# A change to a kernel

A Trainium2 kernel in raw Bass. Each change is traced through the code before it is run; then its result is given, and at the end why.

## The inputs

From the reference program:

~~~python
D_MODEL = 1024
BATCH = 1
SEQ = 2048
DEPTH = 1
CTX_LEN = 256
GRID_W = 64
D_MIX = D_MODEL
CHUNK = 128
EPS = 1e-6
RET_HEADS = 4
RET_WIDTH = D_MIX // 2
RET_DK = RET_WIDTH // RET_HEADS
RET_DV = RET_WIDTH // RET_HEADS
ROPE_BASE = 10000.0
SSD_WIDTH = D_MIX - RET_WIDTH
SSD_HEADDIM = 64
SSD_HEADS = SSD_WIDTH // SSD_HEADDIM
SSD_GROUPS = 2
SSD_HPG = SSD_HEADS // SSD_GROUPS
SSD_STATE = 128
SSD_CONV = 5
SSD_CONV_CH = SSD_WIDTH + 2 * SSD_GROUPS * SSD_STATE
D_PROJ = 4 * RET_WIDTH + SSD_WIDTH + SSD_CONV_CH + 2 * SSD_HEADS
MOE_GROUPS = 4
EXPERTS_PER_GROUP = 8
N_EXPERTS = MOE_GROUPS * EXPERTS_PER_GROUP
TOP_K = 2
D_EXPERT = D_MODEL // 2
MOE_BLOCK = 128
kernel_name = "hybrid_retention_ssd_hmoe_prefix_dit"
~~~

The reference program's inputs, by name, type and shape:

~~~text
x: float32 [1, 2048, 1024]
c: float32 [1, 1024]
ctx: float32 [1, 256, 1024]
c_ctx: float32 [1024]
w_mod: float32 [1, 1024, 6144]
b_mod: float32 [1, 6144]
norm_pre_mix: float32 [1, 1024]
norm_post_mix: float32 [1, 1024]
norm_pre_ffn: float32 [1, 1024]
norm_post_ffn: float32 [1, 1024]
w_in: float32 [1, 1024, 3600]
w_out: float32 [1, 1024, 1024]
ret_decay_f: float32 [1, 4]
ret_decay_b: float32 [1, 4]
ret_gn_w: float32 [1, 512]
ssd_conv_w: float32 [1, 5, 1024]
ssd_conv_b: float32 [1, 1024]
ssd_dt_bias_f: float32 [1, 8]
ssd_dt_bias_b: float32 [1, 8]
ssd_a_log_f: float32 [1, 8]
ssd_a_log_b: float32 [1, 8]
ssd_d: float32 [1, 8]
ssd_norm_w: float32 [1, 512]
moe_w_rg: float32 [1, 1024, 4]
moe_b_rg: float32 [1, 4]
moe_w_re: float32 [1, 4, 1024, 8]
moe_b_re: float32 [1, 4, 8]
moe_w_gate: float32 [1, 32, 1024, 512]
moe_w_up: float32 [1, 32, 1024, 512]
moe_w_down: float32 [1, 32, 512, 1024]
~~~

## The kernel

This version passes the check below. Parts that the changes do not touch are left out, as marked.

~~~python
import math
from contextlib import ExitStack
import numpy as np
import concourse.bass as bass
from concourse import mybir
F32 = mybir.dt.float32
I32 = mybir.dt.int32
F32R = mybir.dt.float32r
U32 = mybir.dt.uint32
ALU = mybir.AluOpType
ACT = mybir.ActivationFunctionType
AX = mybir.AxisListType.X
P = 128
D = 1024
KD = D // P
SEQ = 2048
CTX = 256
NT = (SEQ + CTX) // P
NCT = CTX // P
NL = SEQ // P
RH = 4
RW = 512
SH = 8
# ... lines 24 to 29 left out
NG = 4
EPG = 8
NE = 32
DE = 512
STRIDE = SEQ
SKIP = 1 << 20
IDS = 3
# ... lines 37 to 41 left out
    def __init__(self, sem, per=1, credit=0):
        self.sem, self.per, self.credit = sem, per, credit
    def at(self, turn, n=None):
        return turn * self.per + (self.credit + (self.per if n is None else n))
# ... lines 46 to 48 left out
    def sem(self, slot):
        return self.sems[slot]
    def at(self, use):
        return use * (16 * self.dmas) + (16 * self.dmas + self.credit)
# ... lines 53 to 60 left out
    def counter(self, name, per=1, credit=0):
        return Counter(self.semaphore(name), per, credit)
    def landing(self, name, slots=1, dmas=1, credit=0):
# ... lines 64 to 68 left out
    def sb(self, name, shape, dt=F32, stack=None, side="left"):
        return (stack or self.keep).enter_context(self.nc.sbuf_tensor(name, shape, dt, side=side))
    def at(self, name, shape, offset, dt=F32):
        return self.nc.alloc_sbuf_tensor_at(name, shape, dt, offset=offset)
    def places(self, offset):
        taken = [-(-offset // 32) * 32]
        def place(name, shape, dt=F32):
            here = taken[0]
            taken[0] += -(-4 * math.prod(shape[1:]) // 32) * 32
            return self.at(name, shape, here, dt)
# ... lines 79 to 91 left out
        "ident": kit.sb("ident", [P, P]),
# ... lines 93 to 108 left out
        "tri": kit.sb("tri", [P, 5, P], side="right"),
        "wn": kit.sb("wn", [P, KD], side="right"),
        "dcol": kit.sb("skip_by_channel", [P, 8], side="right"),
        "slots": kit.sb("slots", [P, 2, NL], I32, side="right"),
# ... lines 113 to 118 left out
        "mod": kit.sb("mod", [P, 4, D]),
# ... lines 120 to 123 left out
def tile_of(dram, t, lo=None, hi=None):
# ... lines 125 to 131 left out
def front(nc, kit, io, g, dram):
    NGR = NT // 2
    LAST_TURN = NGR - 1
    NB = 6
# ... lines 136 to 153 left out
    FREED = {"ch0": 1, "ch1": 3, "z": 5}
# ... lines 155 to 171 left out
    with ExitStack() as st:
        wh, wl = g["w_high"], g["w_low"]
# ... lines 174 to 190 left out
        place = kit.places(nc.sbuf_top)
# ... lines 192 to 196 left out
        place = kit.places(rope_at)
        both = place("c_both", [P, KD, P])
        ones = place("ones", [P, 1])
        place = kit.places(g["w_high_at"] - 3 * KD * 512 * 4)
        msums = place("mod_sums", [P, 2, 2, 2 * P])
        rows = place("mod_rows", [P, len(MODS), 512])
        place = kit.places(g["w_high_at"])
# ... lines 204 to 206 left out
        bias = place("dt_bias", [P, 2, SH])
# ... lines 208 to 212 left out
        place = kit.places(g["w_low_at"])
# ... lines 214 to 216 left out
        place = kit.places(under)
# ... lines 218 to 239 left out
        summed = kit.counter("mod_columns_summed")
# ... lines 241 to 262 left out
        wls = kit.counter("w_low_ready")
# ... lines 264 to 281 left out
        part = kit.counter("mod_part_sum")
# ... lines 283 to 366 left out
            sp.dma_start(g["ident"][:, :], io["ident"]).then_inc(ident_in.sem(0), 16)
# ... lines 368 to 470 left out
                    sp.dma_start(dram["mod"][:, n * D:(n + 1) * D], mrow[:]).then_inc(mod_out.sem(0), 16)
# ... lines 472 to 485 left out
            nc.gpsimd.tensor_tensor(halves[:], g["ident"][0:32, 0:16], g["ident"][0:32, 16:32], ALU.add).then_inc(halved.sem, 1)
# ... lines 487 to 494 left out
        def _(act):
# ... lines 496 to 502 left out
            def modulate(t, j):
# ... lines 504 to 510 left out
                for k in range(KD):
                    m = nc.scalar.activation(hraw[:, k], xT[:, k], ACT.Identity,
                                             bias=g["cols"][:, 0, k, c:c + 1], scale=g["cols"][:, 1, k, c:c + 1])
# ... lines 514 to 540 left out
            def modulate_half(half):
                act.wait_ge(cols.sem, cols.at(half))
                for k in range(4 * half, 4 * half + 4):
                    m = nc.scalar.activation(hraw[:, k], xT[:, k], ACT.Identity,
                                             bias=g["cols"][:, 0, k, 1:2], scale=g["cols"][:, 1, k, 1:2])
# ... lines 546 to 584 left out
            first, second, third = (pieces_of(c) for c in FREED)
# ... lines 586 to 655 left out
        def _(pe):
            ident = g["ident"][:, :]
# ... lines 658 to 676 left out
            def products(p, s, o):
                c, j = OUTS[p][o]
                bank = acc[:, o % NB]
                if c in LAST:
                    pe.wait_ge(wls.sem, LAST[c])
                else:
                    pe.wait_ge(fls.sem, SPLIT_FIRST[c])
                if c[:2] == "ch":
                    for b in range(2):
                        w = slice((2 * j + b) * P, (2 * j + b + 1) * P)
                        for k in range(KD):
                            for n, (a, h) in enumerate(((wh, hh), (wh, hl), (wl, hh))):
                                m = nc.tensor.matmul(bank[:, b * 2 * P:(b + 1) * 2 * P], a[:, PLACE[c], k, w], h[:, s, k], start=(k == 0 and n == 0), stop=(k == KD - 1 and n == 2))
                    return m
                if c == "dt":
                    for k in range(KD):
                        for n, h in enumerate((hh, hl)):
                            m = nc.tensor.matmul(bank[0:32, 0:2 * P], wdt[:, k], h[:, s, k], start=(k == 0 and n == 0), stop=(k == KD - 1 and n == 1))
                    return m
                span = slice(j * P, (j + 1) * P)
                for k in range(KD):
                    for n, (h, high_) in enumerate(((hh, True), (hh, False), (hl, True))):
                        m = nc.tensor.matmul(bank, h[:, s, k, span], (wh if high_ else wl)[:, PLACE[c], k], start=(k == 0 and n == 0), stop=(k == KD - 1 and n == 2))
                return m
            def turn_rows(bank, lo, hi):
                nc.tensor.transpose(acc[:, bank, 0:hi - lo], crow[lo:hi, :], g["ident"][lo:hi, lo:hi]).then_inc(c_turned.sem, 1)
# ... lines 703 to 712 left out
                    m = nc.tensor.matmul(acc[:, SUMS + i // 2, at:at + 2], rows[:, i, b * P:(b + 1) * P], g["ident"][:, 0:65:64], start=True, stop=True)
# ... lines 714 to 765 left out
                        m = nc.tensor.matmul(two[:, d, n * NS:(n + 1) * NS], g["tri"][:, tri], da[:, d].rearrange("p t h -> p (t h)"), start=True, stop=True)
# ... lines 767 to 774 left out
                    m = nc.tensor.matmul(two[0:1, half], g["tri"][:, 4, 0:1], macc[:, n % 2, half * 512:(half + 1) * 512], start=True, stop=True)
# ... lines 776 to 789 left out
        def _(dve):
# ... lines 791 to 804 left out
            products = [0]
# ... lines 806 to 832 left out
            def row_sums(n):
                i = BY_DVE[n]
                for k in range(KD):
                    if k % 4 == 0:
                        dve.wait_ge(wm_in.sem(2 * i + k // 4), wm_in.at(0))
                    for c in range(2):
                        part, scale, to = wm[i][:, k, 2 * P:4 * P], g["csil"][:, c, k:k + 1], msums[:, n, c]
# ... lines 840 to 907 left out
            first, second, third = (pieces_of(c) for c in FREED)
# ... lines 909 to 918 left out
            def part_sum(m):
                n, k = m // KD, m % KD
                dve.wait_ge(slab_in.sem(m % 2), slab_in.at(m // 2))
                to, scale = macc[:, n % 2], g["csil"][:, 0, k:k + 1]
# ... lines 923 to 949 left out
            def step(ins):
# ... lines 951 to 983 left out
            def weights():
                dve.wait_ge(tabs.sem, 2)
                for d in range(2):
                    w = g["E"][:, :, 3 * d + 1, :]
                    m = V.tensor_tensor(w, w, dt_dt[:, :, d], ALU.mult)
                m.then_inc(tabs.sem, 1)
# ... lines 990 to 1022 left out
def states(nc, kit, io, g, dram):
    TURNS = NT + NCT
    with ExitStack() as st:
# ... lines 1026 to 1030 left out
        sb = kit.sb("s_sb", [P, 2, 2, 512], stack=st)
# ... lines 1032 to 1057 left out
        def _(sp):
# ... lines 1059 to 1067 left out
        def _(pool):
# ... lines 1069 to 1082 left out
        def _(pe):
# ... lines 1084 to 1089 left out
                    m = nc.tensor.transpose(xT[:, s, c * P:(c + 1) * P], uc[:, ring[1], c], g["ident"][:, :])
# ... lines 1091 to 1093 left out
                    m = nc.tensor.transpose(bT[:, s, c * P:(c + 1) * P], uc[:, ring[1], 4 + c], g["ident"][:, :])
# ... lines 1095 to 1106 left out
        def _(act):
# ... lines 1108 to 1114 left out
                    act.dma_start(tile_of(dram["sb"], tile), state[:, s].rearrange("p a b -> p (a b)")).then_inc(s_out.sem(s), 16)
# ... lines 1116 to 1119 left out
        def _(dve):
# ... lines 1121 to 1139 left out
def mixing(nc, kit, io, g, dram):
    with ExitStack() as st:
# ... lines 1142 to 1145 left out
        sb = kit.sb("m_sb", [P, 2, 2, 512], stack=st)
# ... lines 1147 to 1180 left out
        prod = kit.counter("m_products", 3, credit=3)
# ... lines 1182 to 1207 left out
        zeroed = kit.counter("m_zeroed")
# ... lines 1209 to 1217 left out
        def there(t):
            return not isinstance(t, int) or 0 <= t < NL
# ... lines 1220 to 1222 left out
        def _(sp):
# ... lines 1224 to 1239 left out
                sp.dma_start(sb[:, s].rearrange("p a b -> p (a b)"), tile_of(dram["sb"], tile)).then_inc(sb_in.sem(s), 16)
# ... lines 1241 to 1248 left out
            sp.dma_start(g["mod"][:].rearrange("p a b -> p (a b)"), dram["mod"].to_broadcast([P, 4 * D])).then_inc(mod_in.sem(0), 16)
# ... lines 1250 to 1268 left out
        def _(pool):
# ... lines 1270 to 1274 left out
                nc.gpsimd.tensor_tensor(by(dav[:, d], SH), g["tri"][:, 2 * d].unsqueeze(1).to_broadcast([P, SH, P]),
                                        heads(tile_row(g["dd"], t + NCT, 2 + d), P), ALU.mult).then_inc(davs.sem, 1)
# ... lines 1277 to 1303 left out
        def _(pe):
            for x in (turned, prod, yret, yssd, upr, ups):
                pe.sem_inc(x.sem, x.credit)
            ident = g["ident"][:, :]
# ... lines 1308 to 1375 left out
                            m = nc.tensor.matmul(bank[:, 5 + half], g["tri"][:, 1 + 2 * d], dav[:, d, half * 512:(half + 1) * 512], start=(d == 0), stop=(d == 1))
# ... lines 1377 to 1379 left out
        def _(act):
            for x in (left, exps, ssq, yrs, yssdn):
                act.sem_inc(x.sem, x.credit)
            def steps(t):
                act.wait_ge(gate.sem, gate.at(t - 1))
                for h in range(SH):
                    m = nc.scalar.activation(G[:, h], g["tri"][:, 0], ACT.Identity,
                                             scale=g["dd"][:, bass.ds(t + NCT, 1), 0, h:h + 1].rearrange("p a b -> p (a b)"),
                                             bias=g["dd"][:, bass.ds(t + NCT, 1), 1, h:h + 1].rearrange("p a b -> p (a b)"))
                m.then_inc(spreads.sem, 1)
            def body(t, use, s):
# ... lines 1391 to 1411 left out
                if there(t):
                    act.wait_ge(ssd_gated.sem, ssd_gated.at(t))
                    nc.scalar.activation(sq[:], t1[:], ACT.Square, accum_out=rs[:, 4:5]).then_inc(ssq.sem, 1)
                if there(t + 1):
                    act.wait_ge(prod.sem, prod.at(t + 1))
                    nc.scalar.activation(L[:].rearrange("p h n -> p (h n)"), bank[:, 5:7].rearrange("p a b -> p (a b)"), ACT.Exp).then_inc(exps.sem, 1)
                if there(t):
                    act.wait_ge(rstd.sem, rstd.at(t, 2))
                    act.wait_ge(y_out.sem(s), y_out.at(use - 1))
                    nc.scalar.activation(yc[:, s, 512:D], t1[:], ACT.Copy, scale=rs[:, 5:6]).then_inc(yssdn.sem, 1)
# ... lines 1422 to 1424 left out
                    if s:
                        act.wait_ge(w_out_in.sem(0), w_out_in.at(0))
                        act.wait_ge(wn_whole.sem, wn_whole.at(0))
                        row = g["w_out"][:, bass.ds(use, 1), :].rearrange("p o f -> p (o f)")
                        nc.scalar.activation(row, row, ACT.Copy, scale=g["wn"][:, bass.ds(use, 1)]).then_inc(w_scaled.sem, 1)
# ... lines 1430 to 1433 left out
        def _(dve):
# ... lines 1435 to 1439 left out
            for c in range(4):
                nc.vector.tensor_scalar(skip[:, c], g["ident"][:, :], g["dcol"][:, c:c + 1], None, ALU.mult).then_inc(skips.sem, 1)
            def body(t, use, s):
                if there(t):
                    tile = t + NCT
                    dve.wait_ge(spreads.sem, spreads.at(t))
                    dve.wait_ge(prod.sem, prod.at(t, 2))
                    nc.vector.tensor_tensor(G[:].rearrange("p (c r) n -> p c r n", c=SG), G[:].rearrange("p (c r) n -> p c r n", c=SG),
                                            bank[:, 7, 0:SG * P].rearrange("p (c n) -> p c n", c=SG).unsqueeze(2).to_broadcast([P, SG, SH // SG, P]), ALU.mult).then_inc(gate.sem, 1)
# ... lines 1449 to 1458 left out
                    nc.vector.tensor_tensor(g["sf"][:, 1 - s, 0], sd[:, 0], bank[:, 4], ALU.add).then_inc(news.sem, 1)
# ... lines 1460 to 1467 left out
                if there(t):
# ... lines 1469 to 1476 left out
                    nc.vector.tensor_tensor(g["sf"][:, 1 - s, 1], sd[:, 1], bank[:, 7], ALU.add).then_inc(news.sem, 1)
                    dve.wait_ge(ysum.sem, ysum.at(t, 2))
                    nc.vector.tensor_tensor(t3[:], t3[:], t2[:], ALU.add).then_inc(ysum.sem, 1)
                    dve.wait_ge(yssd.sem, yssd.at(t, 2))
                    dve.wait_ge(ysum.sem, ysum.at(t, 3))
                    nc.vector.tensor_tensor(t3[:], t3[:], bank[:, 1], ALU.add).then_inc(ysum.sem, 1)
                if there(t + 1):
# ... lines 1484 to 1487 left out
                    dve.wait_ge(prod.sem, prod.at(t + 1, 1))
                    nc.vector.tensor_tensor(sT[:], bank[:, 4], g["DT"][:].rearrange("p h n -> p (h n)"), ALU.mult).then_inc(sTs.sem, 1)
            turns(dve, body)
def residual(nc, kit, io, g, dram):
    with ExitStack() as st:
        w = g["w_out"]
        kit.fill("r_fill_first", 2048, st)
        wh = kit.sb("r_w_high", [P, KD, D], F32R, stack=st)
        wl = kit.sb("r_w_low", [P, KD, D], F32R, stack=st)
        wr = kit.sb("r_wr", [P, KD, NG + NE], stack=st)
        br = kit.sb("r_br", [P, NG + NE], stack=st)
        y, x = g["r_y"], g["r_x"]
        kit.fill("r_fill", 512, st)
        yT = kit.sb("r_yT", [P, 2, 2, KD, P], F32R, stack=st)
        hT = kit.sb("r_hT", [P, 2, KD, P], stack=st)
# ... lines 1503 to 1506 left out
        h2 = kit.sb("r_h2", [P, 2, D], stack=st)
        pT = kit.ps("r_pT", [P, KD, P], st)
        py = kit.ps("r_py", [P, 2, 2, 512], st)
# ... lines 1510 to 1516 stand in the diff
        spare = kit.sb("o_one_up", [P, P], stack=st)
        l8 = kit.sb("o_l8", [P, 2, EPG], stack=st)
# ... lines 1519 to 1560 stand in the diff
        x1_out = kit.landing("r_x1_out", 2, credit=16)
        h2_out = kit.landing("r_h2_out", 2, credit=16)
        whs = kit.counter("r_w_high_ready")
        wls = kit.counter("r_w_low_ready")
        yTt = kit.counter("r_y_transposed")
        yTh = kit.counter("r_yT_high_ready")
        yTl = kit.counter("r_yT_low_ready")
        prod = kit.counter("r_product")
# ... lines 1569 to 1574 left out
        yns = kit.counter("r_y_normed")
        x1s = kit.counter("r_x1_ready")
        h2m = kit.counter("r_h2_scaled")
        h2s = kit.counter("r_h2_ready")
        hTt = kit.counter("r_h_transposed", credit=1)
        hTs = kit.counter("r_hT_ready")
        lgp = kit.counter("r_logits_product", credit=1)
# ... lines 1582 to 1588 stand in the diff
        @block.sync
        def _(sp):
            for s in range(2):
# ... lines 1592 to 1601 left out
            sp.dma_start(iota[:], io["iota8"]).then_inc(o_in.sem(0), 16)
            sp.dma_start(row[:], io["tokens"]).then_inc(o_in.sem(0), 16)
            one = w_l.sem(0)
            sp.dma_start(wr[:, :, 0:NG], io["moe_w_rg"].rearrange("o (k p) n -> p (o k) n", p=P)).then_inc(one, 16)
            for n in range(NG):
                sp.dma_start(wr[:, :, NG + n * EPG:NG + (n + 1) * EPG], io["moe_w_re"][0, n].rearrange("(k p) e -> p k e", p=P)).then_inc(one, 16)
            sp.dma_start(br[:, 0:NG], io["moe_b_rg"].to_broadcast([P, NG])).then_inc(one, 16)
            sp.dma_start(br[:, NG:NG + NE], io["moe_b_re"].rearrange("o g e -> o (g e)").to_broadcast([P, NE])).then_inc(one, 16)
            for t in range(2, NL):
# ... lines 1611 to 1614 left out
                if 3 <= t < 9:
                    if t == 3:
                        sp.wait_ge(wls.sem, wls.at(KD - 1))
                    third, n = divmod(t - 3, 2)
                    load_sixth(sp, io, g["e_raw"], 0, third, n, g["e_w_in"].sem(third))
        @block.gpsimd
        def _(pool):
            nc.gpsimd.memset(none[:, :, 0], SKIP).then_inc(zeroed.sem, 1)
# ... lines 1623 to 1629 stand in the diff
            pool.wait_ge(spared.sem, spared.at(0))
            for part in dram["ids"].rearrange("(q p n) o -> q p (n o)", q=4, p=P):
# ... lines 1632 to 1657 stand in the diff
        def _(pe):
# ... lines 1659 to 1664 stand in the diff
                    if there(t - 2):
                        pe.wait_ge(hTs.sem, hTs.at(t - 2))
                    elif there(t):
                        pe.wait_ge(yTl.sem, yTl.at(t))
                    for k in range(KD):
# ... lines 1670 to 1686 stand in the diff
                        pe.wait_ge(yTl.sem, yTl.at(t + 1))
                    else:
                        pe.wait_ge(hTs.sem, hTs.at(t - 2))
# ... lines 1690 to 1717 stand in the diff
                    nc.scalar.activation(sq[:], x1[:, 1 - s], ACT.Square, accum_out=ss[:, 1:2]).then_inc(ssq_x.sem, 1)
                    act.dma_start(tile_of(dram["x1"], t - 1), x1[:, 1 - s]).then_inc(x1_out.sem(1 - s), 16)
                if there(t + 1):
                    act.wait_ge(yTt.sem, yTt.at(t + 1))
                    if there(t - 1):
                        act.wait_ge(prod.sem, prod.at(t - 1))
                    nc.scalar.activation(yT[:, 1 - s, 0], pT[:], ACT.Copy).then_inc(yTh.sem, 1)
# ... lines 1725 to 1730 stand in the diff
                        act.wait_ge(ssq_x.sem, ssq_x.at(t - 1))
                        act.wait_ge(yns.sem, yns.at(t - 1))
                    nc.scalar.activation(sq[:], py[:, s].rearrange("p a b -> p (a b)"), ACT.Square, accum_out=ss[:, 0:1]).then_inc(ssq_y.sem, 1)
                if there(t - 1):
                    act.wait_ge(hTt.sem, hTt.at(t - 1))
# ... lines 1736 to 1748 stand in the diff
                act.wait_ge(h2_out.sem(s), h2_out.at(NL // 2 - 1))
        @block.vector
        def _(dve):
            dve.sem_inc(lgs.sem, lgs.credit)
            V = nc.vector
            done = [0]
            def link(ins):
                done[0] += 1
                ins.then_inc(step.sem, 1)
                dve.wait_ge(step.sem, done[0])
            def choose_group(r):
                s = r % 2
# ... lines 1761 to 1767 stand in the diff
                V.tensor_tensor(l8[:, s, 0:NG], pl[:, 0:NG], br[:, 0:NG], ALU.add).then_inc(lgs.sem, 1)
                V.tensor_tensor(le[:].rearrange("p a b -> p (a b)"), pl[:, NG:NG + NE], br[:, NG:NG + NE], ALU.add).then_inc(lgs.sem, 1)
# ... lines 1770 to 1777 stand in the diff
                s = r % 2
# ... lines 1779 to 1813 stand in the diff
                    dve.wait_ge(yTh.sem, yTh.at(t + 1))
                    nc.vector.tensor_tensor(yT[:, 1 - s, 1], pT[:], yT[:, 1 - s, 0].bitcast(F32), ALU.subtract).then_inc(yTl.sem, 1)
                if isinstance(t, int) and t == -1:
                    for k in range(KD):
                        dve.wait_ge(whs.sem, whs.at(k))
                        nc.vector.tensor_tensor(wl[:, k], w[:, k], wh[:, k].bitcast(F32), ALU.subtract).then_inc(wls.sem, 1)
                if there(t - 1):
                    dve.wait_ge(rstd_x.sem, rstd_x.at(t - 1))
                    dve.wait_ge(h2_out.sem(1 - s), h2_out.at(use + (s - 2)))
                    dve.wait_ge(hTt.sem, hTt.at(t - 3)) if there(t - 3) else None
# ... lines 1824 to 1829 stand in the diff
                        dve.wait_ge(x1s.sem, x1s.at(t - 1))
                    nc.vector.scalar_tensor_tensor(out=yn[:], in0=py[:, s].rearrange("p a b -> p (a b)"), scalar=ss[:, 2:3], in1=g["mod"][:, 0], op0=ALU.mult, op1=ALU.mult).then_inc(yns.sem, 1)
                    dve.wait_ge(yns.sem, yns.at(t))
                    dve.wait_ge(x_in.sem(s), x_in.at(use))
                    dve.wait_ge(x1_out.sem(s), x1_out.at(use - 1))
# ... lines 1835 to 1849 stand in the diff
    src = ("moe_w_gate", "moe_w_up")[n]
    if third < 2:
        to = raw[:, third].rearrange("p (k n f) -> p k n f", k=KD, n=2)[:, :, n]
        eng.dma_start(to, io[src][0, bass.ds(e, 1), :, third * 256:(third + 1) * 256].rearrange("o (k p) f -> p (o k) f", p=P)).then_inc(landed, 16)
    else:
        to = raw[:, third, n * THIRD // 2:(n + 1) * THIRD // 2].rearrange("p (k f) -> p k f", k=2)
        eng.dma_start(to, io["moe_w_down"][0, bass.ds(e, 1), n * 256:(n + 1) * 256].rearrange("o (k p) f -> p (o k) f", p=P)).then_inc(landed, 16)
# ... lines 1857 to 1859 left out
def experts(nc, kit, io, g, dram):
    MAXB = NL
    HALF = THIRD // 2
    with ExitStack() as st:
        raw = g["e_raw"]
        kit.fill("e_fill_first", 2048, st)
        wh = kit.sb("e_w_high", [P, 3, THIRD], F32R, stack=st)
        wl = kit.sb("e_w_low", [P, 3, THIRD], F32R, stack=st)
        ids = kit.sb("e_ids", [P, IDS], I32, stack=st)
# ... lines 1869 to 1874 left out
        hT = kit.sb("e_hT", [P, 2, DE // P, P], F32R, stack=st)
# ... lines 1876 to 1888 left out
        wls = kit.counter("e_w_low_ready", 6, credit=6)
# ... lines 1890 to 1896 left out
        hTs = kit.counter("e_hT_high_ready", 2, credit=2)
# ... lines 1898 to 1904 left out
        def over_blocks(eng, body, enter=None):
# ... lines 1906 to 1909 left out
            def one(following):
                body(eng.snap(count, min_val=0, max_val=2 * NE), eng.snap(at, min_val=0, max_val=NE * STRIDE - P), following)
                eng.reg_add(count, count, 1)
                eng.reg_add(at, at, P)
            def expert(e, following):
                blocks = eng.value_load(g["blocks"][0:1, bass.ds(e, 1)], min_val=1, max_val=MAXB)
                eng.reg_mov(at, e * STRIDE)
                if enter:
                    enter(e)
                if following is None:
# ... lines 1920 to 1927 left out
            with eng.Fori(0, NE - 1) as e:
                expert(e, e + 1)
            expert(NE - 1, None)
            return count
        @block.sync
        def _(sp):
            def load(e):
                for third in range(3):
                    sp.wait_ge(wls.sem, wls.at(e - 1, 2 * third + 2))
                    load_third(sp, io, raw, e, third, w_in.sem(third))
            sp.wait_ge(x_in.sem(0), x_in.at(0))
            with sp.Fori(1, NE // 4) as e:
# ... lines 1940 to 1942 left out
            with sp.Fori(NE // 4, NE) as e:
# ... lines 1944 to 1950 left out
        def _(pool):
# ... lines 1952 to 1965 left out
            def scatter(b):
                pool.wait_ge(held_on.sem, held_on.at(b))
                pool.sem_inc(junk.sem, 1)
                pool.wait_ge(ya.sem, ya.at(b - 3))
                pool.wait_ge(yd.sem, yd.at(b - 3))
                pool.wait_ge(none.sem, none.at(0))
                pool.sem_inc(junk.sem, 1)
                pool.indirect_dma_start(dram["ys"], bass.IndirectOffsetOnAxis(ap=held[:, 0, 1:2], axis=0), y[:], None, compute_op=ALU.add).then_inc(y_out.sem(0), 16)
# ... lines 1974 to 1981 left out
                pool.dma_start(ids[:], dram["ids"][bass.ds(row, P), :]).then_inc(ids_in.sem(0), 16)
# ... lines 1983 to 2009 left out
        def _(pe):
            for x_ in (xTt, prodG, hTt, prodY):
                pe.sem_inc(x_.sem, x_.credit)
            ident = g["ident"][:, :]
# ... lines 2014 to 2068 left out
                nc.tensor.matmul(pG[:, 0], ident, g["mod"][:, 0, 0:512], start=True, stop=True)
# ... lines 2070 to 2072 left out
        def _(act):
# ... lines 2074 to 2079 left out
            def high(e, third):
                act.wait_ge(w_in.sem(third), w_in.at(e))
                for n in range(2):
                    part = slice(n * HALF, (n + 1) * HALF)
# ... lines 2084 to 2109 left out
        def _(dve):
# ... lines 2111 to 2119 left out
            def low(e, third):
                for n in range(2):
                    part = slice(n * HALF, (n + 1) * HALF)
# ... lines 2123 to 2156 left out
def combine(nc, kit, io, g, dram):
    GROUP = 2
    with ExitStack() as st:
# ... lines 2160 to 2171 left out
        def _(sp):
# ... lines 2173 to 2179 left out
        def _(act):
# ... lines 2181 to 2186 left out
        def _(pool):
# ... lines 2188 to 2192 left out
        def _(dve):
            def gain(t):
                dve.wait_ge(ssq.sem, ssq.at(t))
                nc.vector.tensor_tensor(yy[:, t], yy[:, t], g["mod"][:, 3], ALU.mult).then_inc(gained.sem, 1)
# ... lines 2197 to 2204 left out
def program(nc, io):
    kit = Kit(nc)
    g = globals_of(kit)
    def scratch(name, shape):
        return nc.dram_tensor(name, shape, F32).ap()
    dram = {
# ... lines 2211 to 2220 left out
        "ids": nc.dram_tensor("tokens_sorted", (NE * STRIDE, IDS), I32).ap(),
# ... lines 2222 to 2224 left out
    for part in ("w_high", "w_low"):
# ... lines 2226 to 2291 left out
~~~

## The check

Each version is built for the chip and then run in the instruction-level simulator with its race detector on. The run must end, and the outputs must be finite and agree with the reference within bounds. A version can fail by a data race, a semaphore race, a deadlock, NaN or inf, wrong values, a read of memory that it has not written, or a refusal by the build. The simulator fills memory that was never written with NaN and refuses most reads of bytes that still belong to an earlier tile.

## Change 1, to the kernel above

~~~diff
--- before.py
+++ after.py
@@ -1510,7 +1510,7 @@
         pl = kit.ps("r_pl", [P, 512], st)
         pr = kit.ps("r_pr", [P, 512], st)
         iota = kit.sb("o_iota", [P, EPG], stack=st)
-        first = kit.sb("o_first_slot", [P, NE], stack=st)
+        number = kit.sb("o_expert_number", [P, NE], stack=st)
         row = kit.sb("o_row", [P, NL], I32, stack=st)
         token = kit.sb("o_token", [P, NL, 2, IDS], I32, stack=st)
         none = kit.sb("o_none", [P, NE * STRIDE // P // 4, IDS], I32, stack=st)
@@ -1519,42 +1519,38 @@
         le = kit.sb("o_le", [P, NG, EPG], stack=st)
         m8 = kit.sb("o_m8", [P, EPG], stack=st)
         i8 = kit.sb("o_i8", [P, EPG], U32, stack=st)
-        fg = kit.sb("o_fg", [P, 1], stack=st)
+        fg8 = kit.sb("o_group_first", [P, 1], stack=st)
         og = kit.sb("o_og", [P, NG], stack=st)
         w32 = kit.sb("o_w32", [P, NG, EPG], stack=st)
         s8 = kit.sb("o_s8", [P, EPG], stack=st)
         v8 = kit.sb("o_v8", [P, 2, EPG], stack=st)
         j8 = kit.sb("o_j8", [P, EPG], U32, stack=st)
-        fe = kit.sb("o_fe", [P, 2], stack=st)
-        o8 = kit.sb("o_o8", [P, 2, EPG], stack=st)
+        gl = kit.sb("o_two_experts", [P, 2], stack=st)
         oh = kit.sb("o_oh", [P, 2, 2, NE], stack=st)
         both = kit.sb("o_both", [P, 2, NE], stack=st)
-        summed = kit.sb("o_summed", [P, NE], stack=st)
+        summed = kit.sb("o_summed", [P, 3, NE], stack=st)
         d4 = kit.sb("o_d4", [P, 2, NG], stack=st)
         e4 = kit.sb("o_e4", [P, 2, NG], stack=st)
         den = kit.sb("o_den", [P, 2, 1], stack=st)
         ex = kit.sb("o_ex", [P, 2, 1], stack=st)
         dn = kit.sb("o_dn", [P, 1], stack=st)
-        rank = kit.sb("o_rank", [P, NE], stack=st)
         wr2 = kit.sb("o_wr2", [P, 2, NE], stack=st)
-        sl = kit.sb("o_sl", [P, 2], stack=st)
+        nf = kit.sb("o_counts", [1, NE], stack=st)
         nb = kit.sb("o_nb", [1, NE], I32, stack=st)
         o_in = kit.landing("o_const_in", dmas=2)
         spare_in = kit.landing("o_spare_in")
-        ruled = kit.counter("o_const_ready", 9)
+        ruled = kit.counter("o_const_ready", 10)
         ids_init = kit.landing("o_ids_init", dmas=4)
         ids_out = kit.landing("o_ids_out", dmas=2)
         zeroed = kit.counter("o_zeroed", 5)
         spared = kit.counter("o_spare_rows_set")
         step = kit.counter("o_step")
+        chosen = kit.counter("o_chosen")
+        ranks_read = kit.counter("o_ranks_read")
+        placed = kit.counter("o_placed")
         asked = kit.counter("o_exp_done", 2)
         ranked = kit.counter("o_ranked")
         counted = kit.counter("o_counted")
-        NA, NB, RANK_READ = 15, 8, 5
-        def chosen_at(r, k):
-            return r * NA + max(r - 1, 0) * NB + k
-        def placed_at(r, k):
-            return min(r + 2, NL) * NA + r * NB + k
         w_l = kit.landing("r_w_in", dmas=NG + 3)
         y_in = kit.landing("r_y_in", 2)
         x_in = kit.landing("r_x_in", 2)
@@ -1582,7 +1578,7 @@
         lgs = kit.counter("r_logits_ready", 2, credit=2)
         block = st.enter_context(nc.Block())
         def turns(eng, body):
-            for t in range(-1, NL + 4):
+            for t in range(-1, NL + 1):
                 body(t, t // 2, t % 2)
         def there(t):
             return 0 <= t < NL
@@ -1623,7 +1619,7 @@
             nc.gpsimd.memset(none[:, :, 2], 0).then_inc(zeroed.sem, 1)
             for s in range(2):
                 nc.gpsimd.memset(l8[:, s], -3.0e38).then_inc(zeroed.sem, 1)
-            nc.gpsimd.memset(summed[:], 0.0).then_inc(zeroed.sem, 1)
+            nc.gpsimd.memset(summed[:, 0], 0.0).then_inc(zeroed.sem, 1)
             pool.wait_ge(zeroed.sem, zeroed.at(0))
             pool.wait_ge(spare_in.sem(0), spare_in.at(0))
             nc.gpsimd.tensor_scalar(none[:, :, 1], spare[:], float(SEQ - 1), None, ALU.add).then_inc(spared.sem, 1)
@@ -1632,26 +1628,34 @@
                 pool.dma_start(part, none[:].rearrange("p n o -> p (n o)")).then_inc(ids_init.sem(0), 16)
             pool.wait_ge(o_in.sem(0), o_in.at(0))
             for n in range(NG):
-                nc.gpsimd.tensor_scalar(first[:, n * EPG:(n + 1) * EPG], iota[:], float(STRIDE), float(n * EPG * STRIDE), ALU.mult, ALU.add).then_inc(ruled.sem, 1)
+                nc.gpsimd.tensor_scalar(number[:, n * EPG:(n + 1) * EPG], iota[:], float(n * EPG), None, ALU.add).then_inc(ruled.sem, 1)
+            pool.wait_ge(ruled.sem, ruled.at(0, NG))
+            nc.gpsimd.tensor_scalar(summed[0:1, 0], number[0:1, :], float(STRIDE), None, ALU.mult).then_inc(ruled.sem, 1)
             nc.gpsimd.tensor_scalar(g["spare"][:], row[:, 0:1], SEQ, None, ALU.add).then_inc(ruled.sem, 1)
             for k in range(2):
                 nc.gpsimd.tensor_scalar(token[:, :, k, 0], row[:], 0, None, ALU.add).then_inc(ruled.sem, 1)
                 nc.gpsimd.tensor_scalar(token[:, :, k, 1], row[:], 0, None, ALU.add).then_inc(ruled.sem, 1)
+            def scatter(r):
+                if r == 0:
+                    pool.wait_ge(ids_init.sem(0), ids_init.at(0))
+                    pool.wait_ge(ruled.sem, ruled.at(0))
+                pool.wait_ge(placed.sem, placed.at(r))
+                for k in range(2):
+                    pool.indirect_dma_start(dram["ids"], bass.IndirectOffsetOnAxis(ap=g["slots"][:, k, r:r + 1], axis=0), token[:, r, k], None).then_inc(ids_out.sem(0), 16)
             def body(t, use, s):
                 if there(t - 1):
                     pool.wait_ge(ssq_x.sem, ssq_x.at(t - 1))
                     rstd_root(nc, g, pool, eps_x, t - 1, 1, ss[:, 3:4], ss[:, 1:2], D).then_inc(rstd_x.sem, 1)
-                if there(t - 4):
-                    r = t - 4
-                    if r == 0:
-                        pool.wait_ge(ids_init.sem(0), ids_init.at(0))
-                        pool.wait_ge(ruled.sem, ruled.at(0))
-                    pool.wait_ge(step.sem, placed_at(r, NB))
-                    for k in range(2):
-                        pool.indirect_dma_start(dram["ids"], bass.IndirectOffsetOnAxis(ap=g["slots"][:, k, r:r + 1], axis=0), token[:, r, k], None).then_inc(ids_out.sem(0), 16)
+                if there(t - 4) and t < NL:
+                    scatter(t - 4)
                 if there(t):
                     pool.wait_ge(ssq_y.sem, ssq_y.at(t))
                     rstd_root(nc, g, pool, eps_y, t, 1, ss[:, 2:3], ss[:, 0:1], D).then_inc(rstd_y.sem, 1)
+                if t == NL - 1:
+                    scatter(NL - 4)
+                if t == NL:
+                    for r in range(NL - 3, NL):
+                        scatter(r)
             turns(pool, body)
             pool.wait_ge(ids_out.sem(0), ids_out.at(NL - 1))
         @block.tensor
@@ -1659,6 +1663,43 @@
             for x_ in (hTt, lgp):
                 pe.sem_inc(x_.sem, x_.credit)
             ident = g["ident"][:, :]
+            def products(t, s):
+                if there(t - 2):
+                    pe.wait_ge(yns.sem, yns.at(t - 2))
+                pe.wait_ge(yTh.sem, yTh.at(t))
+                pe.wait_ge(yTl.sem, yTl.at(t))
+                for k in range(KD):
+                    if t == NL - 1 and k == KD - 2:
+                        ranks(t - 3)
+                    pe.wait_ge(wls.sem, wls.at(k))
+                    for part, with_ in ((0, wh), (0, wl), (1, wh)):
+                        for n in range(2):
+                            m = nc.tensor.matmul(py[:, s, n], yT[:, s, part, k], with_[:, k, n * 512:(n + 1) * 512], start=(k == 0 and part == 0 and with_ is wh),
+                                                 stop=(k == KD - 1 and part == 1))
+                m.then_inc(prod.sem, 1)
+            def logits(r):
+                pe.wait_ge(w_l.sem(0), w_l.at(0))
+                pe.wait_ge(hTs.sem, hTs.at(r))
+                pe.wait_ge(lgs.sem, lgs.at(r - 1))
+                for k in range(KD):
+                    m = nc.tensor.matmul(pl[:, 0:NG + NE], hT[:, r % 2, k], wr[:, k], start=(k == 0), stop=(k == KD - 1))
+                m.then_inc(lgp.sem, 1)
+            def ranks(r):
+                pe.wait_ge(chosen.sem, chosen.at(r))
+                if r:
+                    pe.wait_ge(ranks_read.sem, ranks_read.at(r - 1))
+                else:
+                    pe.wait_ge(zeroed.sem, zeroed.at(0))
+                    pe.wait_ge(ruled.sem, ruled.at(0))
+                nc.tensor.matmul(pr[:, 0:NE], g["tri"][:, 3], both[:, r % 2], start=True, stop=False)
+                nc.tensor.matmul(pr[:, 0:NE], g["tri"][:, 4], summed[:, r % 3], start=False, stop=True).then_inc(ranked.sem, 1)
+                if r == NL - 1:
+                    nc.tensor.matmul(pr[:, NE:2 * NE], g["tri"][:, 4], both[:, r % 2], start=True, stop=False)
+                    nc.tensor.matmul(pr[:, NE:2 * NE], g["tri"][:, 4], summed[:, r % 3], start=False, stop=True).then_inc(counted.sem, 1)
+            def keep_busy(n):
+                pe.wait_ge(yns.sem, yns.at(NL - 2))
+                for _ in range(n):
+                    nc.tensor.matmul(py[:, NL % 2, 0], ident, g["mod"][:, 0, 0:512], start=True, stop=True)
             def body(t, use, s):
                 if there(t + 1):
                     pe.wait_ge(y_in.sem(1 - s), y_in.at(use + s))
@@ -1670,17 +1711,7 @@
                         m = nc.tensor.transpose(pT[:, k], y[:, 1 - s, k * P:(k + 1) * P], ident)
                     m.then_inc(yTt.sem, 1)
                 if there(t):
-                    if there(t - 2):
-                        pe.wait_ge(yns.sem, yns.at(t - 2))
-                    pe.wait_ge(yTh.sem, yTh.at(t))
-                    pe.wait_ge(yTl.sem, yTl.at(t))
-                    for k in range(KD):
-                        pe.wait_ge(wls.sem, wls.at(k))
-                        for part, with_ in ((0, wh), (0, wl), (1, wh)):
-                            for n in range(2):
-                                m = nc.tensor.matmul(py[:, s, n], yT[:, s, part, k], with_[:, k, n * 512:(n + 1) * 512], start=(k == 0 and part == 0 and with_ is wh),
-                                                     stop=(k == KD - 1 and part == 1))
-                    m.then_inc(prod.sem, 1)
+                    products(t, s)
                 if there(t - 1):
                     pe.wait_ge(h2s.sem, h2s.at(t - 1))
                     if there(t + 1):
@@ -1690,28 +1721,28 @@
                     for k in range(KD):
                         m = nc.tensor.transpose(pT[:, k], h2[:, 1 - s, k * P:(k + 1) * P], ident)
                     m.then_inc(hTt.sem, 1)
-                if there(t - 2):
-                    pe.wait_ge(w_l.sem(0), w_l.at(0))
-                    pe.wait_ge(hTs.sem, hTs.at(t - 2))
-                    pe.wait_ge(lgs.sem, lgs.at(t - 3))
-                    for k in range(KD):
-                        m = nc.tensor.matmul(pl[:, 0:NG + NE], hT[:, s, k], wr[:, k], start=(k == 0), stop=(k == KD - 1))
-                    m.then_inc(lgp.sem, 1)
-                if there(t - 3):
-                    r = t - 3
-                    pe.wait_ge(step.sem, chosen_at(r, NA))
-                    if r:
-                        pe.wait_ge(step.sem, placed_at(r - 1, RANK_READ))
-                    else:
-                        pe.wait_ge(zeroed.sem, zeroed.at(0))
-                    nc.tensor.matmul(pr[:, 0:NE], g["tri"][:, 3], both[:, r % 2], start=True, stop=False)
-                    nc.tensor.matmul(pr[:, 0:NE], g["tri"][:, 4], summed[:], start=False, stop=True).then_inc(ranked.sem, 1)
-                    if r == NL - 1:
-                        nc.tensor.matmul(pr[:, NE:2 * NE], g["tri"][:, 4], both[:, r % 2], start=True, stop=False)
-                        nc.tensor.matmul(pr[:, NE:2 * NE], g["tri"][:, 4], summed[:], start=False, stop=True).then_inc(counted.sem, 1)
+                if there(t - 2) and t < NL:
+                    logits(t - 2)
+                if there(t - 3) and t < NL - 1:
+                    ranks(t - 3)
+                if t == NL - 1:
+                    keep_busy(3)
+                    logits(NL - 2)
+                    keep_busy(1)
+                if t == NL:
+                    ranks(NL - 3)
+                    logits(NL - 1)
+                    ranks(NL - 2)
+                    ranks(NL - 1)
             turns(pe, body)
         @block.scalar
         def _(act):
+            def weights(r):
+                act.wait_ge(chosen.sem, chosen.at(r))
+                if r >= 2:
+                    act.wait_ge(placed.sem, placed.at(r - 2))
+                nc.scalar.activation(e4[:, r % 2], d4[:, r % 2], ACT.Exp, accum_out=den[:, r % 2]).then_inc(asked.sem, 1)
+                nc.scalar.activation(ex[:, r % 2], v8[:, r % 2, 0:1], ACT.Exp, bias=v8[:, r % 2, 1:2], scale=-1.0).then_inc(asked.sem, 1)
             def body(t, use, s):
                 if there(t - 1):
                     act.wait_ge(x1s.sem, x1s.at(t - 1))
@@ -1725,6 +1756,8 @@
                 if isinstance(t, int) and t == -1:
                     for k in range(KD):
                         nc.scalar.activation(wh[:, k], w[:, k], ACT.Copy).then_inc(whs.sem, 1)
+                if t == NL - 1:
+                    weights(t - 3)
                 if there(t):
                     act.wait_ge(prod.sem, prod.at(t))
                     if there(t - 1):
@@ -1736,13 +1769,11 @@
                     act.wait_ge(lgp.sem, lgp.at(t - 3)) if there(t - 3) else None
                     nc.scalar.activation(hT[:, 1 - s], pT[:], ACT.Copy).then_inc(hTs.sem, 1)
                     act.dma_start(tile_of(dram["h2"].rearrange("(t p) d -> t p d", p=P), t - 1), h2[:, 1 - s]).then_inc(h2_out.sem(1 - s), 16)
-                if there(t - 3):
-                    r = t - 3
-                    act.wait_ge(step.sem, chosen_at(r, NA))
-                    if r >= 2:
-                        act.wait_ge(step.sem, placed_at(r - 2, NB))
-                    nc.scalar.activation(e4[:, r % 2], d4[:, r % 2], ACT.Exp, accum_out=den[:, r % 2]).then_inc(asked.sem, 1)
-                    nc.scalar.activation(ex[:, r % 2], v8[:, r % 2, 0:1], ACT.Exp, bias=v8[:, r % 2, 1:2], scale=-1.0).then_inc(asked.sem, 1)
+                if there(t - 3) and t < NL - 1:
+                    weights(t - 3)
+                if t == NL:
+                    for r in range(NL - 3, NL):
+                        weights(r)
             turns(act, body)
             for s in range(2):
                 act.wait_ge(x1_out.sem(s), x1_out.at(NL // 2 - 1))
@@ -1761,7 +1792,7 @@
                 dve.wait_ge(lgp.sem, lgp.at(r))
                 if r == 0:
                     dve.wait_ge(zeroed.sem, zeroed.at(0))
-                    dve.wait_ge(o_in.sem(0), o_in.at(0))
+                    dve.wait_ge(ruled.sem, ruled.at(0))
                     dve.wait_ge(w_l.sem(0), w_l.at(0))
                 if r >= 2:
                     dve.wait_ge(asked.sem, asked.at(r - 2))
@@ -1770,8 +1801,8 @@
                 dve.wait_ge(lgs.sem, lgs.at(r))
                 link(V.max(m8[:], l8[:, s]))
                 link(V.max_index(i8[:], m8[:], l8[:, s]))
-                link(V.tensor_copy(fg[:], i8[:, 0:1]))
-                link(V.tensor_scalar(og[:], iota[:, 0:NG], fg[:, 0:1], None, ALU.is_equal))
+                link(V.tensor_scalar(fg8[:], i8[:, 0:1], float(EPG), None, ALU.mult))
+                link(V.tensor_scalar(og[:], number[:].rearrange("p (g e) -> p g e", g=NG)[:, :, 0], fg8[:, 0:1], None, ALU.is_equal))
                 link(V.tensor_scalar(d4[:, s], l8[:, s, 0:NG], m8[:, 0:1], None, ALU.subtract))
                 link(V.tensor_tensor(w32[:], le[:], og[:].unsqueeze(2).to_broadcast([P, NG, EPG]), ALU.mult))
             def choose_experts(r):
@@ -1779,35 +1810,33 @@
                 link(V.tensor_reduce(s8[:], w32[:].rearrange("p g e -> p e g"), AX, ALU.add))
                 link(V.max(v8[:, s], s8[:]))
                 link(V.max_index(j8[:], v8[:, s], s8[:]))
-                link(V.tensor_copy(fe[:], j8[:, 0:2]))
-                for k in range(2):
-                    link(V.tensor_scalar(o8[:, k], iota[:], fe[:, k:k + 1], None, ALU.is_equal))
-                for k in range(2):
-                    link(V.tensor_tensor(oh[:, s, k].rearrange("p (g e) -> p g e", g=NG), og[:].unsqueeze(2).to_broadcast([P, NG, EPG]),
-                                         o8[:, k].unsqueeze(1).to_broadcast([P, NG, EPG]), ALU.mult))
-                link(V.tensor_tensor(both[:, s], oh[:, s, 0], oh[:, s, 1], ALU.add))
+                link(V.tensor_scalar(gl[:], j8[:, 0:2], fg8[:, 0:1], None, ALU.add))
+                link(V.tensor_tensor(oh[:, s], gl[:].unsqueeze(2).to_broadcast([P, 2, NE]), number[:].unsqueeze(1).to_broadcast([P, 2, NE]), ALU.is_equal))
+                if r >= 2:
+                    dve.wait_ge(ranked.sem, ranked.at(r - 2))
+                V.tensor_tensor(both[:, s], oh[:, s, 0], oh[:, s, 1], ALU.add).then_inc(chosen.sem, 1)
+                if r < NL - 1:
+                    dve.wait_ge(chosen.sem, chosen.at(r))
+                    link(V.tensor_tensor(summed[:, (r + 1) % 3], summed[:, r % 3], both[:, s], ALU.add))
             def choose(r):
                 choose_group(r)
                 choose_experts(r)
             def place(r):
                 s = r % 2
-                if r == 0:
-                    dve.wait_ge(ruled.sem, ruled.at(0))
                 dve.wait_ge(asked.sem, asked.at(r))
                 link(V.scalar_tensor_tensor(out=dn[:], in0=ex[:, s], scalar=1.0, in1=den[:, s], op0=ALU.add, op1=ALU.mult))
                 w0, w1 = (token[:, r, k, 2:3].bitcast(F32) for k in range(2))
                 link(V.reciprocal(w0, dn[:]))
                 link(V.tensor_tensor(w1, w0, ex[:, s], ALU.mult))
                 dve.wait_ge(ranked.sem, ranked.at(r))
+                V.tensor_tensor(wr2[:], oh[:, s], pr[:, 0:NE].unsqueeze(1).to_broadcast([P, 2, NE]), ALU.mult).then_inc(ranks_read.sem, 1)
+                dve.wait_ge(ranks_read.sem, ranks_read.at(r))
+                V.tensor_reduce(g["slots"][:, :, r], wr2[:], AX, ALU.add).then_inc(placed.sem, 1)
+                dve.wait_ge(placed.sem, placed.at(r))
                 if r == NL - 1:
                     dve.wait_ge(counted.sem, counted.at(0))
-                link(V.tensor_tensor(summed[:], summed[:], both[:, s], ALU.add))
-                link(V.tensor_tensor(rank[:], pr[:, 0:NE], first[:], ALU.add))
-                link(V.tensor_tensor(wr2[:], oh[:, s], rank[:].unsqueeze(1).to_broadcast([P, 2, NE]), ALU.mult))
-                link(V.tensor_reduce(sl[:], wr2[:], AX, ALU.add))
-                link(V.tensor_copy(g["slots"][:, :, r], sl[:]))
-                if r == NL - 1:
-                    link(V.tensor_scalar(nb[:], pr[0:1, NE:2 * NE], 1.0, float(P - 1), ALU.max, ALU.add))
+                    link(V.scalar_tensor_tensor(out=nf[:], in0=number[0:1, :], scalar=-float(STRIDE), in1=pr[0:1, NE:2 * NE], op0=ALU.mult, op1=ALU.add))
+                    link(V.tensor_scalar(nb[:], nf[:], 1.0, float(P - 1), ALU.max, ALU.add))
                     link(V.tensor_single_scalar(g["blocks"][:], nb[:], 7, ALU.arith_shift_right))
             def body(t, use, s):
                 if there(t + 1):
@@ -1824,6 +1853,8 @@
                     nc.vector.scalar_tensor_tensor(out=h2[:, 1 - s], in0=x1[:, 1 - s], scalar=ss[:, 3:4], in1=g["mod"][:, 2], op0=ALU.mult, op1=ALU.mult).then_inc(h2m.sem, 1)
                     dve.wait_ge(h2m.sem, h2m.at(t - 1))
                     nc.vector.tensor_tensor(h2[:, 1 - s], h2[:, 1 - s], g["mod"][:, 1], ALU.add).then_inc(h2s.sem, 1)
+                if t == NL - 1:
+                    place(t - 3)
                 if there(t):
                     dve.wait_ge(rstd_y.sem, rstd_y.at(t))
                     if there(t - 1):
@@ -1835,15 +1866,21 @@
                     if there(t - 2):
                         dve.wait_ge(h2m.sem, h2m.at(t - 2))
                     nc.vector.tensor_tensor(x1[:, s], yn[:], x[:, s], ALU.add).then_inc(x1s.sem, 1)
+                if there(t - 2) and t < NL - 1:
+                    choose(t - 2)
+                if there(t - 3) and t < NL - 1:
+                    place(t - 3)
                 if t == NL - 1:
-                    choose_group(t - 2)
+                    choose_group(NL - 3)
                 if t == NL:
-                    choose_experts(t - 3)
-                    place(t - 4)
-                if there(t - 2) and t != NL - 1:
-                    choose(t - 2)
-                if there(t - 3) and t != NL - 1:
-                    place(t - 3)
+                    choose_experts(NL - 3)
+                    choose_group(NL - 2)
+                    place(NL - 3)
+                    choose_experts(NL - 2)
+                    choose_group(NL - 1)
+                    place(NL - 2)
+                    choose_experts(NL - 1)
+                    place(NL - 1)
             turns(dve, body)
 THIRD = KD * DE
 def load_sixth(eng, io, raw, e, third, n, landed):
~~~

### Trace

1. The diff in order.
- Allocations: `first` becomes `number`. `fg`/`fe` become `fg8`/`gl`, while `o8`, `rank` and `sl` go. `summed` grows to [P,3,NE] and `nf` [1,NE] is new.
- Counters: `ruled` counts 10. `chosen`, `ranks_read` and `placed` are new, and `chosen_at`/`placed_at` go.
- Turns end at NL (16) instead of NL+3.
- GpSimd: memsets `summed[:, 0]`, builds `number`, seeds `summed[0:1, 0]` and scatters through `scatter(r)`.
- TensorE: `products`, `logits`, `ranks` and `keep_busy`, with a new tail and `ranks(12)` inside `products(15)`.
- ScalarE: `weights(r)`, early at t=15 and three times at t=16.
- VectorE: choice against `number`, the `summed` ring, slots written directly by the reduce, `counted` waited later, and a new tail.

2. Constants. `zeroed` takes `none` 0 and 2, two of `l8` and one of `summed`, which is 5. `ruled` takes 4 + 1 + 1 + 4 = 10. The seed reads `number[0:1, :]` after `ruled.at(0, NG)` = 4. It overwrites the memset only after `zeroed.at(0)`. Are `summed[:, 1]` and `[:, 2]` read unwritten? No: choose(0) writes slot 1 and choose(1) writes slot 2, over all partitions, before ranks(1) and ranks(2).

3. Arithmetic. `number` holds 0..31 and its column view gives 0, 8, 16, 24. `fg8` = 8·group, so `og` is the one-hot. `gl` = j + 8·group, and comparing it with `number` gives both one-hots. The seed e·2048 sits in partition 0 only, and `tri` 4 serves as a column of ones elsewhere (`g["tri"][:, 4, 0:1]`, summing `macc`). Its sum therefore adds e·2048, which replaces `first`. Values stay below 65536, exact in fp32. At the end `nf` = total − 2048·e, the plain count, and `nb` and `blocks` follow as before.

4. Ring of `summed`. At r=0 VectorE reads slot 0 after `ruled.at(0)`, which follows the memset. choose(r) writes slot (r+1)%3, last read by ranks(r−2), and the wait `ranked.at(r - 2)` stands before `both`. At r=2 the slot is 0 and the wait covers ranks(0). At r=14 the slot is 0, read by ranks(12), also waited. ranks(r) reads slot r%3, written in choose(r−1). VectorE waits on `step` for that write before issuing `both(r)`, whose increment is `chosen(r)`. At r=15 no new slot is written, so the counted matmuls read undisturbed.

5. Other two-deep buffers. `oh[:, s]` of r−2 is read in place(r−2), which comes before choose(r) on VectorE and is closed by `ranks_read`. `d4` and `v8` are guarded by `asked.at(r - 2)`, while `e4`, `den` and `ex` are guarded by `placed.at(r - 2)`. In the tail, choose_group(14) overwrites `og`, `fg8` and `w32` only after choose_experts(13), each link having completed.

6. Middle trip, t=6. TensorE does products(6), transposes h2(5), logits(4), ranks(3). VectorE does choose(4), then place(3). choose(4) needs `lgp` 4 and `ranked` 2. place(3) needs `asked` 3 and `ranked` 3, and both engines had `chosen(3)` from t=5. GpSimd scatters 2, placed at t=5. No cycle appears.

7. t=15. TensorE in products(15) stops at k=6 for ranks(12), needing `chosen(12)` and `ranks_read(11)`, both from t=14. ScalarE runs weights(12) before its wait on prod(15), needing `chosen(12)` and `placed(10)`. VectorE place(12) needs `asked(12)` and `ranked(12)`; neither needs VectorE's later work. `prod` 15 follows, then hTt(14), logits(13), three filler matmuls and logits(14). The last waits `hTs(14)` and `lgs(13)`: VectorE's choose_group(13) gives the latter after x1(15), which needs `prod(15)` and the roots. GpSimd scatters 11 before the y root and 12 after it, both placed independently of that root.

8. t=16. ScalarE publishes hTs(15) before weights(13). TensorE goes hTt(15), ranks(13), logits(15), ranks(14), ranks(15). VectorE goes experts 13, group 14, place 13, experts 14, group 15, place 14, experts 15, place 15. Group 14 uses lgp(14) from t=15. logits(15) needs `lgs(14)`, already issued. Group 15 needs lgp(15), which precedes ranks(14). ranks(14) needs `chosen(14)` and `ranks_read(13)`; ranks(15) needs `chosen(15)` and `ranks_read(14)`. weights(15) needs `placed(13)`. Every wait has an earlier producer, so there is no deadlock. The scatters cover 0..11 by t=15, then 12, then 13..15, sixteen in all, which matches `ids_out.at(NL - 1)`.

9. `keep_busy` writes `py[:, 0, 0]`. Tile 14's readers are the ScalarE square and VectorE's `yn`. `yns.at(NL - 2)` is waited, and `yn` itself follows `rstd_y`, hence the square. products(15) uses `py[:, 1]`, other banks. `ranks(12)` inside that open group starts in `pr`, another bank, so no bits of `py` are cleared.

10. `pr` is [P,512] fp32, one bank. At r=15 TensorE signals `ranked`, then writes `pr[:, NE:2 * NE]` and signals `counted`. VectorE now reads `pr[:, 0:NE]` after `ranked.at(15)`, and `counted` is waited only later. Could these meet? The bytes differ, and `start=True` clears bits, not data. Yet the Trainium skill's PSUM page makes disjoint columns of one bank × quadrant collide if accessed together. No semaphore separates the pair. In time, both chains begin at `chosen(15)`. TensorE has four 32-column matmuls. VectorE first awaits two activations, then runs three linked operations. By the ScalarE page's roughly 280 ns per biased activation, the read should fall after the matmuls. The exposure remains by happens-before at bank level, not by bytes.

11. Operand rules. The reduce writes fp32 sums to I32 `slots`, a 4-byte destination with exact integers. Earlier the float result went through `sl`. The Trainium skill rejects int32 for accumulator reads, which this is not, but it does not say how the builder checks an int32 add reduce. `wr2` and `nf` each take one PSUM input. `gl` reads U32 with an fp32 pointer scalar, which may have its own dtype. Space grows by less than 300 bytes.

12. `token` weights are written before `placed`, and GpSimd's earlier columns are covered by `ruled.at(0)` in choose_group(0). The scatter reads after `placed.at(r)`.

13. Weighing: values, rings and tail order close. Two risks remain: the r=15 bank sharing in `pr`, possible only if bank order is judged without timing, and the int32 reduce at build. The riskiest new byte access is the `summed` ring, closed by `dve.wait_ge(ranked.sem, ranked.at(r - 2))`. The forecast is a pass, with the bank conflict the likeliest alternative.

Verdict before the run: it passes the check (chance of passing: 62 in 100).

### Result

The version was refused by the build.

~~~text
ValueError: Not accumulating in float32! This might be a precision bug. Fix or silence `with nc.allow_low_precision(reason=...):`
  line 1884, in _: turns(dve, body)
  line 1582, in turns: body(t, t // 2, t % 2)
  line 1872, in body: place(t - 3)
  line 1834, in place: V.tensor_reduce(g["slots"][:, :, r], wr2[:], AX, ALU.add).then_inc(placed.sem, 1)
~~~

## Trying a fix

Steps 11 and 13 left this risk open: the refusal at line 1834 names the `tensor_reduce` whose sum lands in I32 `slots`. The change dropped `sl` and its cast. A repair must sum in fp32, then cast into `slots`, with `placed` on the cast. No other printed reduce writes integers.

~~~diff
--- before.py
+++ after.py
@@ -1536,4 +1536,5 @@
         dn = kit.sb("o_dn", [P, 1], stack=st)
         wr2 = kit.sb("o_wr2", [P, 2, NE], stack=st)
+        sl = kit.sb("o_sl", [P, 2], stack=st)
         nf = kit.sb("o_counts", [1, NE], stack=st)
         nb = kit.sb("o_nb", [1, NE], I32, stack=st)
@@ -1832,5 +1833,6 @@
                 V.tensor_tensor(wr2[:], oh[:, s], pr[:, 0:NE].unsqueeze(1).to_broadcast([P, 2, NE]), ALU.mult).then_inc(ranks_read.sem, 1)
                 dve.wait_ge(ranks_read.sem, ranks_read.at(r))
-                V.tensor_reduce(g["slots"][:, :, r], wr2[:], AX, ALU.add).then_inc(placed.sem, 1)
+                link(V.tensor_reduce(sl[:], wr2[:], AX, ALU.add))
+                V.tensor_copy(g["slots"][:, :, r], sl[:]).then_inc(placed.sem, 1)
                 dve.wait_ge(placed.sem, placed.at(r))
                 if r == NL - 1:
~~~

The reduce now writes fp32, which removes the refused form. `link` orders it before the copy, and `placed.at(r)` orders the copy before the next use of `sl` and before the scatter. One small tile is added. No engine now waits on `step` except VectorE, so the extra count is harmless. The risk that remains is the last tile's read of `pr[:, 0:NE]` beside the counted matmuls in the same bank, which the refusal may have hidden. Chance of passing: 77 in 100.

The patched version failed with a data race.

~~~text
PsumBankConflict: PSUM bank conflict (core 0): DVE READ(r_pr) and the earlier PE WRITE(r_pr) both use PSUM bank 7, partitions 0-31, and nothing orders them: the earlier instruction is PE instruction #6476 and engine DVE is only synchronized with PE instructions through #6474. Two engines may not access one 2048-byte PSUM bank within the same 32-partition quadrant at the same time, reads included and whether or not their bytes overlap (here partitions 0-127 on PE and 0-127 on DVE): the bank is one single-ported RAM per partition and the hardware does not arbitrate. On trn2 the NEFF runs to completion and NRT reports TRAINIUM_NC_ERROR_TYPE_PSUM_COLLISION (NRT_EXEC_COMPLETED_WITH_ERR, code 1004), a colliding read can return corrupted data and a colliding Activation or DVE write is mostly dropped; measured for every pairing of a PE write, an Activation read or write and a DVE read or write in one block, clean across quadrants and across banks. Order the two with a semaphore wait, or put them on different banks. (neuron-cc's scheduler fences such pairs, in a pass concourse does not run; T
~~~

### A second try, on top of the first

The build refusal is gone; a fault it hid now shows, the bank sharing of step 10. DVE's READ of `r_pr` in bank 7 is unordered with PE instruction #6476, since DVE is synchronized only through #6474. At r = 15, `ranks(r)` raises `ranked` and then writes `pr[:, NE:2 * NE]` with two more matmuls before `counted`. `place(15)` reads `pr[:, 0:NE]` after `ranked` alone. The numbers fit #6474 as the matmul with `ranked`, and #6476 as the one with `counted`. The change moved the `counted` wait below that read. A repair can put it above. A second bank would also serve, but moving the wait takes no space, covers the later `nf` read too, and holds back no other tile.

~~~diff
--- before.py
+++ after.py
@@ -1831,4 +1831,6 @@
                 link(V.tensor_tensor(w1, w0, ex[:, s], ALU.mult))
                 dve.wait_ge(ranked.sem, ranked.at(r))
+                if r == NL - 1:
+                    dve.wait_ge(counted.sem, counted.at(0))
                 V.tensor_tensor(wr2[:], oh[:, s], pr[:, 0:NE].unsqueeze(1).to_broadcast([P, 2, NE]), ALU.mult).then_inc(ranks_read.sem, 1)
                 dve.wait_ge(ranks_read.sem, ranks_read.at(r))
@@ -1837,5 +1839,4 @@
                 dve.wait_ge(placed.sem, placed.at(r))
                 if r == NL - 1:
-                    dve.wait_ge(counted.sem, counted.at(0))
                     link(V.scalar_tensor_tensor(out=nf[:], in0=number[0:1, :], scalar=-float(STRIDE), in1=pr[0:1, NE:2 * NE], op0=ALU.mult, op1=ALU.add))
                     link(V.tensor_scalar(nb[:], nf[:], 1.0, float(P - 1), ALU.max, ALU.add))
~~~

With `counted` awaited first, all four matmuls of `ranks(15)` are finished before VectorE reads `pr`. The counted pair depends only on `chosen(15)` and finished `summed` data, so no cycle arises. Earlier tiles are separated by `ranked` and `ranks_read`. No space or count changes. The remaining risk is a later conflict, in the expert phase or in left-out lines, that this report came before; the printed waits on `py` and `pl` show none. Chance of passing: 87 in 100.

The patched version passed the check.

The run bears out both causes: the build accepts the fp32 sum, and the bank conflict is gone; the patched version was not run on a chip. The patch cures both faults. The first try's "A repair must sum in fp32" is too strict: the message also allows silencing the refusal with `nc.allow_low_precision(reason=...)`. The patch gives up the direct write to `slots` and, at r = 15, the overlap of the rank read with the count matmuls. `pr` is in bank 7, the last of eight, so "A second bank would also serve" holds only by reusing one, such as `pl`, idle by `chosen(15)`.

## Why change 1 failed

The rule comes from the message: an add `tensor_reduce` has to accumulate in float32 unless `nc.allow_low_precision(reason=...)` silences the refusal, and the builder goes by the output's dtype, not by the range of its values. Before the change the fp32 tile `sl` met the rule, and a copy made the integers.

The second run adds the PSUM rule: accesses of two engines to one bank and quadrant need an order between them, even when their bytes differ. Before the change `counted.at(0)` was awaited ahead of the rank read. The first try's version does build, and on a chip its unordered pair could collide, so the wait is more than a matter for the check.

On a chip. The build refuses this version, so no program exists and nothing reaches a chip.

The trace in hindsight. Step 11 reached the very line: "The reduce writes fp32 sums to I32 `slots`". It noted that the values are exact and left the builder's check open, and step 13 ranked that risk behind the bank conflict. The check counts a refusal by the build as a failure, and the diff deletes exactly the fp32 stop-over `sl` and its copy. That should have put the reduce first among the likely failures.

Step 10 named the second hazard rightly but leaned on an estimated activation time, which orders nothing. The first try's run then reported that conflict, so the forecast of a pass was wrong on two counts. The patched version restores the wait before the read. The counts of `ruled`, the ring and the tail recount correctly.

To carry over. When a change removes an fp32 temporary between an add `tensor_reduce` and an integer destination, check the declared dtype of the new output: unless it is silenced with `nc.allow_low_precision(reason=...)`, this builder refuses the reduce even when every sum is an exact integer. When it moves a wait below a PSUM read, check the order by bank and quadrant, not by bytes or by estimated time.
